# A change to a kernel

A Trainium2 kernel in raw Bass. Each change is traced through the code before it is run; then its result is given, and at the end why.

## The inputs

From the reference program:

~~~python
D_MODEL = 1024
BATCH = 1
SEQ = 256
DEPTH = 2
HEAD_DIM = 64
N_FOX = 6
N_DSA = 5
N_SB = 5
N_IDX_HEADS = 8
IDX_DIM = 64
TOPK_MAX = 256
N_MEM = 256
N_CA_HEADS = 4
CA_HEAD_DIM = 128
D_FF = 2816
ROPE_THETA = 10000.0
Q_BLOCK = 128
NORM_EPS = 1e-6
N_BRANCH = 3
HALF_STEP = 0.5
FGATE_BIAS_OFFSET = 3.0
FOX_W = N_FOX * HEAD_DIM
DSA_W = N_DSA * HEAD_DIM
SB_W = N_SB * HEAD_DIM
CA_W = N_CA_HEADS * CA_HEAD_DIM
IN_SPLITS = (3 * FOX_W, N_FOX, 3 * DSA_W, N_IDX_HEADS * IDX_DIM, IDX_DIM, N_IDX_HEADS, 3 * SB_W, N_BRANCH * D_MODEL)
D_IN = 3 * FOX_W + N_FOX + 3 * DSA_W + N_IDX_HEADS * IDX_DIM + IDX_DIM + N_IDX_HEADS + 3 * SB_W + N_BRANCH * D_MODEL
MIX_WIDTH = D_MODEL
SSD_HEADS = 8
SSD_HEAD_DIM = 64
SSD_INNER = SSD_HEADS * SSD_HEAD_DIM
SSD_GROUPS = 2
SSD_STATE = 128
SSD_CONV = 4
SSD_CHUNK = 256
SSD_XBC = SSD_INNER + 2 * SSD_GROUPS * SSD_STATE
SC_HEADS = 4
SC_HEAD_DIM = 64
SC_WIDTH = SC_HEADS * SC_HEAD_DIM
SC_CONV = 3
NSA_HEADS = 4
NSA_HEAD_DIM = 64
def setup_inputs(seed=0):
    out = dict(first_inputs(seed))
    for name, value in second_inputs(seed + 1).items():
        if name != "x":
            out[name + "_2"] = value
    return out
def setup_inputs(seed=0):
    import zlib
    import numpy as np
    out = dict(_drawn_inputs(seed))
    spreads = {}
    factors = {'ca_norm': 6.855,
     'mem_norm': 6.093,
     'ssd_d_2': 5.052,
     'ssd_norm_w_2': 3.205,
     'cmp_k_pos_2': 64.0,
     'cmp_v_pos_2': 28.475,
     'ffn_norm_w_2': 3.147,
     'ffn_conv_b_2': 3.199,
     'final_norm_w_2': 8.691,
     'ffn2_norm': 3.374}
    for name, (base, spread) in spreads.items():
        noise = np.random.default_rng([zlib.crc32(name.encode()), seed]).standard_normal(out[name].shape)
        drawn = base * np.exp(spread * noise) if base else spread * noise
        out[name] = jnp.asarray(drawn.astype(out[name].dtype))
    for name, factor in factors.items():
        out[name] = (out[name] * factor).astype(out[name].dtype)
    return out
~~~

## The kernel

This version passes the check below. Parts that the changes do not touch are left out, as marked.

~~~python
import numpy as np
import concourse.bass as bass
from concourse import mybir
import itertools
from contextlib import ExitStack
F32 = mybir.dt.float32
I32 = mybir.dt.int32
ALU = mybir.AluOpType
ACT = mybir.ActivationFunctionType
AX = mybir.AxisListType
P = 128
D = 1024
S = 256
T = S // P
C = D // P
# ... lines 16 to 26 left out
N_J = 11
# ... lines 28 to 59 left out
    half = HD // 2
# ... lines 61 to 97 left out
class Banks:
    def __init__(self, n, where):
        self.n, self.where, self.queue = n, where, [(b, None) for b in range(4)]
    def count(self, entries):
        for i in range(entries):
# ... lines 103 to 108 stand in the diff
    def take(self, kind, releaser="dve_released"):
        b, _ = self.queue.pop(0)
        self.queue.append((b, releaser))
# ... lines 112 to 121 left out
        self.queue = [(b, r) for b, r in self.queue if b < 4]
# ... lines 123 to 125 left out
        self.queue = [(b, None) for b, _ in self.queue]
    def released(self, name="dve_released"):
        return self.n.value(name) + sum(r == name for _, r in self.queue)
def build(nc, io, out, plan, found):
    const_at, _ = constants()
    n_const = sum(w for _, w in const_at.values())
    ctx = ExitStack()
    with ctx:
        ctx.enter_context(nc.allow_non_contiguous_dma(reason="a few broadcast vectors"))
        def sb(name, shape, dt=F32):
            return ctx.enter_context(nc.sbuf_tensor(name, shape, dt))
        ring = [sb(f"ring{r}", [P, SLOT]) for r in range(RING)]
        xT = sb("xT", [P, C, S])
        xg = sb("xg", [P, C, S])
        hT = sb("hT", [P, C, S])
        memN = sb("memN", [P, C, S])
        rbc = sb("rbc", [P, S])
# ... lines 143 to 151 left out
        rows1 = sb("rows1", [P, P])
# ... lines 153 to 156 left out
        b4 = sb("b4", [P, 4, S])
# ... lines 158 to 160 left out
        bank = [ctx.enter_context(nc.psum_tensor(f"bank{i}", [P, 512], F32)) for i in range(8)]
# ... lines 162 to 164 left out
        ident = K("ident")
# ... lines 166 to 223 left out
        final_gain, out_rows = ca(D), ca(T, D)
# ... lines 225 to 246 left out
        sem = {name: ctx.enter_context(nc.semaphore(name)) for name in (
            [f"weights_in{r}" for r in range(RING)]
            + ["ident_in", "x_in0", "x_in1", "consts_in",
               "gains_in", "rows1_in", "rows2_in", "bcast_in",
               "positions_in", "mem_in",
               "down_used",
# ... lines 253 to 287 left out
        def seen(engine, kind):
            i = seen_at.get((engine, kind), 0)
            seen_at[engine, kind] = i + 1
            return bank[where[kind][i]]
# ... lines 292 to 309 left out
        SLOTS2C = [X2[2:4], X2[4:6], X2[6:8]]
        SLOTS2Z = [Z2[0:2], Z2[2:4]]
# ... lines 312 to 325 stand in the diff
            return gains[:, 16 * i + 8 * l + c:16 * i + 8 * l + c + 1]
        def gain2(l, at, c=0):
# ... lines 328 to 356 left out
        class Loader:
            def __init__(self, sp, n):
                self.sp, self.n, self.g, self.used = sp, n, 0, [None] * RING
            def slot(self, used_by):
                last = self.used.pop(0)
                self.used.append(used_by)
                if last:
                    self.sp.wait_ge(sem[last[0]], self.n(*last))
# ... lines 365 to 372 left out
            def down(self, w, l, rows, order=None):
                slots = -(-rows // (2 * P))
                tail = slots - tail_of(slots)
                for k in range(slots):
                    r = self.slot(("down_used", 1) if k < tail else ("acc_done", 4 if k == tail else 0))
                    v = ring[r][:, :].rearrange("p (c n) -> p c n", n=D)
                    first = P * order[2 * k] if order else 2 * P * k
# ... lines 380 to 416 left out
        def _(sp):
# ... lines 418 to 457 left out
            for l in range(DEPTH):
# ... lines 459 to 463 left out
                for half in range(2):
                    r = ld.slot(("cmp_done", 1))
                    v = ring[r][:, :].rearrange("p (j n) -> p j n", n=P)
                    for p0, w in ((0, "cmp_k_w1_2"), (HD, "cmp_v_w1_2")):
                        sp.dma_start(v[p0:p0 + HD, :, :],
# ... lines 469 to 472 left out
                for tiles in SLOTS2Z:
# ... lines 474 to 483 stand in the diff
        def of(g):
# ... lines 485 to 499 left out
        def _(pe):
            n = Counts()
            banks = Banks(n, where)
            slots = Slots(n)
            def free(kind, releaser="dve_released"):
                last = banks.oldest()
                if last:
                    pe.wait_ge(sem[last[0]], last[1])
                return bank[banks.take(kind, releaser)]
            def acc(m):
                return bank[4 + m // 2][:, (m % 2) * S:(m % 2 + 1) * S]
            def up(b, view, a, width, src, first=False, tile=None):
                for k in range(C):
                    if tile is not None and k == C // 2:
                        norm_step(tile - 0.5)
                    if first and k % 2 == 0:
                        pe.wait_ge(sem["xg_ready"], n("xg_ready"))
# ... lines 517 to 526 left out
            def norm_step(tile):
# ... lines 528 to 536 left out
                elif tile == factors_at:
# ... lines 538 to 542 left out
                    for src, a in ((rstd, 0), (rstd2, S)) if two else ((rstd, 0),):
                        for t in range(T):
                            mm = pe.matmul(bank[5][:, a + t * P:a + (t + 1) * P], src[:, t:t + 1].to_broadcast([P, P]),
                                           ident, start=True, stop=True)
# ... lines 547 to 549 left out
            late = [False]
# ... lines 551 to 587 left out
            def down(src, chunks, ready, last_rows=P):
                d = Down(src, range(chunks), last_rows)
                n_slots = -(-chunks // 2)
                first = 2 * (n_slots - tail_of(n_slots))
# ... lines 592 to 616 left out
            def gate_tiles(count):
                for _ in range(count // 2):
# ... lines 619 to 621 left out
                    for j in range(2):
                        b = free("gate_done", "act_released")
                        up(b, view, j * P, P, hT).then_inc(sem["gate_done"], 1)
# ... lines 625 to 651 left out
            def vec_turn(f):
                if f in (16, 18):
# ... lines 654 to 656 left out
                    for g in range(4):
                        mm = pe.transpose(b[:, g * P:(g + 1) * P], rows2[:, l, g, :], ident)
# ... lines 659 to 670 stand in the diff
                pe.wait_ge(sem["t_ready"], n("t_ready"))
                for f in range(EARLY_S, N_F):
                    slots.next(2)
                    a11, a12, a21, a22 = blocks_up(slots.r)
                    i = len(sum_slots)
                    s1, s2, s3, s4 = sums_of(i, P, 4)
                    ra, rb, rc = (bank[k][:, 0:P] for k in SETS[f % 2])
# ... lines 678 to 684 stand in the diff
                              (a22, t4, ra, 4, False)), snap0)
                    n("snapped", 4)
                    sum_slots.append((slots.loaded, ("product_done", n("product_done", 7)), (slots.r, None)))
                    if between:
                        between(f)
                down_s(PASS, lambda: pe.wait_ge(sem["gu_ready"], gu0 + N_F - 1))
# ... lines 691 to 694 left out
            def products(seven, snap0):
                for a, b_, out_, snap, start in seven:
                    if snap:
                        pe.wait_ge(sem["snapped"], snap0 + snap)
# ... lines 699 to 701 left out
                    mm.then_inc(sem["product_done"], 1)
            def ffn2_s():
                gu0, gate0, snap0 = n.value("gu_ready"), n.value("gate_ready"), n.value("snapped")
                for p, f in enumerate(ORDER2[:EARLY2]):
# ... lines 706 to 708 left out
                    for half in range(2 if f < 21 else 1):
                        b = free("up_done")
                        up(b, view, half * P, P, xg, first=(p == 0 and half == 0)).then_inc(sem["up_done"], 1)
                        norm_step(2 * p + half)
                pe.wait_ge(sem["t_ready"], n("t_ready"))
                for q in range(len(ORDER2) - EARLY2):
# ... lines 715 to 718 left out
                    ra, rb, rc = (bank[k][:, 0:P] for k in SETS[1 - q % 2])
# ... lines 720 to 722 left out
                    if q == 1:
                        pe.wait_ge(sem["dve_released"], banks.released())
                    if q >= 2:
                        pe.wait_ge(sem["gate_ready"], gate0 + EARLY2 + q - 1)
                        pe.wait_ge(sem["snapped"], snap0 + 5 * (q - 1))
# ... lines 728 to 733 left out
                    pe.wait_ge(sem["gate_ready"], gate0 + len(ORDER2) - tiles)
                    pe.wait_ge(sem["snapped"], snap0 + 5 * (last_ - tiles))
                down_s(PASS2, lambda: read(1), lambda: read(0), lambda: pe.wait_ge(sem["gu_ready"], gu0 + len(ORDER2)),
                       ALONE)
# ... lines 738 to 742 left out
            def down_s(passes, first_banks, second_banks=None, all_gu=None, alone=()):
                tg0, pairs_ = n.value("tg_ready"), passes[-1][-1] + 1
                for half in range(2):
# ... lines 746 to 749 left out
                    for js in passes:
                        view, _ = slots.next(2 + 2 * len(alone) if js == passes[-1] else 2)
# ... lines 752 to 758 left out
                        def product(name, where_, part, k):
                            j = js[k]
                            moving = dict(P1=guT[:, 2 * j, 0:P], P2=guT[:, 2 * j + 1, 0:P], P3=guT[:, 2 * j + 1, P:S],
                                          P4=Tg[:, j, 3, :], P5=Tg[:, j, 0, :], P6=Tg[:, j, 1, :], P7=Tg[:, j, 2, :])[name]
                            for m in range(2):
                                mm = pe.matmul(bank[4 * half + where_][:, S * part + P * m:S * part + P * (m + 1)],
                                               stat[name][:, k, P * m:P * (m + 1)], moving,
                                               start=(j == 0 and part == 0 and m == 0), stop=(j == pairs_ - 1),
                                               skip_group_check=True)
                            return mm
# ... lines 769 to 809 left out
                            last[i].then_inc(sem["attn_done"], 1)
# ... lines 811 to 828 left out
                pe.matmul(b[:, S + 8:S + 16], incl, lf[:, 1, :], start=False, stop=True).then_inc(sem["attn_done"], 1)
# ... lines 830 to 833 left out
                pe.wait_ge(sem["dve_released"], banks.released() - T)
# ... lines 835 to 847 left out
                      .then_inc(sem["attn_done"], 1)
# ... lines 849 to 856 left out
                        .then_inc(sem["attn_done"], 1)
# ... lines 858 to 882 left out
                        .then_inc(sem["attn_done"], 1)
# ... lines 884 to 899 left out
                        .then_inc(sem["attn_done"], 1)
# ... lines 901 to 913 left out
                        pe.wait_ge(sem["dve_released"], outputs_kept)
# ... lines 915 to 947 left out
                    pe.wait_ge(sem["dve_released"], queries - 2 + 2 * i)
# ... lines 949 to 954 left out
                        mm.then_inc(sem["attn_done"], 1)
# ... lines 956 to 972 left out
                    mm.then_inc(sem["attn_done"], 1)
                weighed = banks.released() - CA_H
                down(coT, CA_H, lambda k: (sem["dve_released"], weighed + k + 1))
            def mixer2():
                def tiles_of(slots_, kind="proj_done", releaser="dve_released"):
                    for tiles in slots_:
# ... lines 979 to 981 left out
                        for j, (name, i, _) in enumerate(tiles):
                            early = name == "sc" and i < 4
# ... lines 984 to 998 left out
                                mm.then_inc(sem["attn_done"], 1)
# ... lines 1000 to 1011 left out
                pe.wait_ge(sem["dve_released"], banks.released() - 2)
# ... lines 1013 to 1045 left out
                          start=True, stop=True).then_inc(sem["attn_done"], 1)
                for h in range(SSD_H):
                    b = free("attn_done")
                    spread_row(b[:, 0:S], h, 32 * (h % 4), 32, S, True, True).then_inc(sem["attn_done"], 1)
                tiles_of(SLOTS2C[2:3])
                pe.wait_ge(sem["dve_released"], banks.released() - 2)
# ... lines 1052 to 1058 left out
                            mm.then_inc(sem["attn_done"], 1)
# ... lines 1060 to 1065 left out
                    mm.then_inc(sem["attn_done"], 1)
# ... lines 1067 to 1071 left out
                      .then_inc(sem["attn_done"], 1)
# ... lines 1073 to 1078 left out
                                   for h in (2 * i, 2 * i + 1)]).then_inc(sem["attn_done"], 1)
# ... lines 1080 to 1092 left out
                pe.wait_ge(sem["act_released"], banks.released("act_released"))
# ... lines 1094 to 1099 left out
                        .then_inc(sem["attn_done"], 1)
# ... lines 1101 to 1106 left out
                mm.then_inc(sem["attn_done"], 1)
# ... lines 1108 to 1111 left out
                for t in range(T):
                    mm = pe.matmul(b[:, t * P:(t + 1) * P], rstd[:, t:t + 1].to_broadcast([P, P]), ident,
                                   start=True, stop=True)
                mm.then_inc(sem["attn_done"], 1)
                out_.chunk(3)
                scaled = n.value("operand_ready")
                out_.tail(4, lambda k: (sem["operand_ready"], scaled + k - 3))
# ... lines 1119 to 1129 stand in the diff
                    for t in range(T):
                        mm = pe.transpose(acc(m)[:, t * P:(t + 1) * P], x_in[:, t, m * P:(m + 1) * P], ident)
                mm.then_inc(sem["acc_done"], 1)
                n("acc_done")
            pe.wait_ge(sem["rows1_in"], 16 * 5)
# ... lines 1135 to 1141 stand in the diff
                late[0] = True
                proj(UP1)
                for cols in TOK1:
                    tokens(len(cols), sum(w for _, w, _ in cols), hT)
# ... lines 1146 to 1154 left out
            for half in range(2):
                for k in range(2):
                    pe.wait_ge(sem["xg_ready"], n("xg_ready"))
# ... lines 1158 to 1162 left out
                    mm.then_inc(sem["attn_done"], 1)
            norm_step(0)
        @block.scalar
        def _(act):
# ... lines 1167 to 1169 left out
            def norm(order=range(4), two=False):
                for k in order:
                    act.wait_ge(sem["x_ready"], n("x_ready"))
                    ins = act.activation(hT[:, 2 * k:2 * k + 2, :], xT[:, 2 * k:2 * k + 2, :], ACT.Square)
                    for j in range(2 if two else 0):
                        ins = act.activation((a4, b4)[k // 2][:, 2 * (k % 2) + j, :], xT[:, 2 * k + j, :], ACT.Square,
                                             scale=gains[:, 80 + 2 * k + j:81 + 2 * k + j])
                    ins.then_inc(sem["sq_done"], 1)
# ... lines 1178 to 1235 left out
            def ffn_s(between=None):
                def sigmoid(f):
                    act.wait_ge(sem["gate_ready"], n("gate_ready"))
                    act.activation(e4[:, f % 4, :], a4[:, f % 4, :], ACT.Sigmoid).then_inc(sem["gate_sigmoid"], 1)
                for f in range(EARLY_S):
                    if f < EARLY_S - 1:
                        sigmoid(f)
                    n("up_done", 2)
                    seen("act", "up_done")
                    seen("act", "up_done")
                for f in range(EARLY_S, N_F):
                    ra, _, rc = (bank[k][:, 0:P] for k in SETS[f % 2])
                    keep = snaps[f % 2]
                    p0 = n.value("product_done")
                    for k, (product, src) in enumerate(((1, ra), (2, rc), (3, ra), (5, ra))):
                        if k == 3:
                            sigmoid(f - 1)
                        act.wait_ge(sem["product_done"], p0 + product)
                        act.activation(keep[:, k, :], src, ACT.Copy).then_inc(sem["snapped"], 1)
# ... lines 1255 to 1258 left out
            def ffn2_s(l):
# ... lines 1260 to 1263 left out
                def gate_tap(p):
                    act.wait_ge(sem["gate_ready"], n("gate_ready"))
                    first_tap(e4[:, p % 4, :], a4[:, p % 4, :], p, 0).then_inc(sem["gate_tapped"], 1)
                def up_part(p, tap):
                    if tap == 2:
                        first_tap(ups[:, p % 4, :], b4[:, p % 4, :], p, 1)
                        return
                    c = 66 + 44 * tap + 22 + ORDER2[p]
                    if tap == 1:
                        act.wait_ge(sem["up_convolved"], n.value("up_convolved"))
                        n("up_convolved")
                    act.activation(up_parts[:, tap, :], b4[:, p % 4, :], ACT.Copy, scale=vecs2[:, l, c:c + 1])                       .then_inc(sem["up_tapped"], 1)
                def silu(p):
                    w = min(P, D_FF2 - ORDER2[p] * P)
                    act.wait_ge(sem["conv_done"], n("conv_done"))
# ... lines 1279 to 1298 stand in the diff
                    keep = snaps[p % 2]
                    p0 = n.value("product_done")
                    def snap(k, product, src):
                        if p < len(ORDER2):
# ... lines 1303 to 1312 stand in the diff
                    if q:
                        up_part(p - 1, 1)
                        up_part(p - 1, 0)
                    snap(3, 5, ra)
                    silu(p - 1)
                    if p < len(ORDER2):
                        act.wait_ge(sem["product_done"], p0 + 7)
                        act.activation(b4[:, p % 4, 0:P], ra, ACT.Copy).then_inc(sem["snapped"], 1)
# ... lines 1321 to 1335 left out
            def loads2(l, part):
# ... lines 1337 to 1344 left out
                elif part < 5:
                    tap = part - 1
# ... lines 1347 to 1360 left out
                else:
                    b0 = 16 + 24 * l
                    load(bcast[:, b0:b0 + 8], io["ssd_dt_bias_2"][l].partition_broadcast(P), "bcast_in")
                    load(bcast[:, b0 + 8:b0 + 16], io["ssd_a_log_2"][l].partition_broadcast(P), "bcast_in")
# ... lines 1365 to 1371 stand in the diff
                    act.wait_ge(sem["sin_in"], n("sin_in"))
# ... lines 1373 to 1391 left out
                    act.wait_ge(sem["attn_done"], n("attn_done"))
# ... lines 1393 to 1408 left out
                for j in range(2):
                    for t in range(T):
                        act.wait_ge(sem["gate_done"], n("gate_done"))
                        act.activation(cv[:, t, 2 * P * j:2 * P * (j + 1)], seen("act", "gate_done")[:, 0:2 * P],
                                       ACT.Copy).then_inc(sem["act_released"], 1)
# ... lines 1414 to 1455 left out
        def _(pool):
# ... lines 1457 to 1479 left out
            def turned_sums(js):
# ... lines 1481 to 1487 stand in the diff
                if l == 0:
                    power(mem_rstd[:, :], mem_ms[:, :], 2, "mem_rstd_done")
                turned_sums(range(4, N_J))
                for _ in range(3):
# ... lines 1492 to 1495 left out
            def ffn2_s(l):
                gu0, snap0 = n.value("gu_ready"), n.value("snapped")
                def taps(p):
# ... lines 1499 to 1502 left out
                    pool.wait_ge(sem["up_tapped"], n("up_tapped"))
# ... lines 1504 to 1510 stand in the diff
                    keep = snaps[p % 2]
                    pool.tensor_tensor(b4[:, p % 4, P:S], keep[:, 3, :], keep[:, 1, :], ALU.add)\
                        .then_inc(sem["up_summed"], 1)
                    if due[0][0] <= p - 3:
                        at, j = due.pop(0)
                        pool.wait_ge(sem["gu_ready"], gu0 + at + 1)
# ... lines 1517 to 1519 left out
                for at, j in due:
                    pool.wait_ge(sem["gu_ready"], gu0 + at + 1)
# ... lines 1522 to 1532 left out
        def _(v):
            n = Counts()
            def ts(out_, in_, s1, s2, op0, op1=None):
                if op1 is None:
                    return v.tensor_scalar(out_, in_, s1, None, op0=op0)
                return v.tensor_scalar(out_, in_, s1, s2, op0=op0, op1=op1)
            def tt(out_, a, b, op):
                return v.tensor_tensor(out_, a, b, op)
            def stt(out_, in0, s, in1, op0, op1):
                return v.scalar_tensor_tensor(out_, in0, s, in1, op0=op0, op1=op1)
# ... lines 1543 to 1546 left out
            def boundary(kind, gained, scale=1.0):
                def add_squares(k):
                    v.wait_ge(sem["sq_done"], n("sq_done"))
                    if k:
                        tt(hT[:, 0:2, :], hT[:, 0:2, :], hT[:, 2 * k:2 * k + 2, :], ALU.add)
                        v.drain()
                for k in range(4):
                    xs = xT[:, 2 * k:2 * k + 2, :]
# ... lines 1555 to 1564 stand in the diff
                        .then_inc(sem["xg_ready"], 1)
                    if k:
                        add_squares(k - 1)
                add_squares(3)
                tt(hT[:, 0, :], hT[:, 0, :], hT[:, 1, :], ALU.add).then_inc(sem["sums_ready"], 1)
            def two_factors():
# ... lines 1571 to 1576 left out
                ts(ms[:, :], rstd2[:, :], 1.0 / D, EPS, ALU.mult, ALU.add).then_inc(sem["ms_done"], 1)
# ... lines 1578 to 1580 left out
                v.tensor_copy(topw[:, 0, :], bank[5][:, 0:S])
                v.tensor_copy(rbc[:, :], bank[5][:, S:2 * S])
                v.drain()
# ... lines 1584 to 1591 stand in the diff
            def normed(factors=row_factors):
                factors()
                for k in range(2):
                    tt(hT[:, 4 * k:4 * k + 4, :], xg[:, 4 * k:4 * k + 4, :], spread(4), ALU.mult)\
# ... lines 1596 to 1601 left out
            def rope_angles(part):
# ... lines 1603 to 1620 left out
                else:
                    ts(ang, ang, 3.1415925, -3.1415925, ALU.min, ALU.max).then_inc(sem["sin_in"], 1)
                v.drain()
            ROPE_AT = {8: 0, 9: 1, 12: 2, 13: 3, 18: 4, 19: 5, 20: 6}
            def mem_work(f):
                if f == 8:
                    v.wait_ge(sem["mem_squared"], n("mem_squared", T))
                    ts(mem_ms[:, :], mem_ss[:, :], 1.0 / D, EPS, ALU.mult, ALU.add).then_inc(sem["ms_done"], 1)
# ... lines 1629 to 1654 left out
            def make_sums():
                i = made[0]
                made[0] += 1
                loaded, _, (r, js) = sum_slots[i]
                if i >= 3:
                    v.wait_ge(sem[sum_slots[i - 3][1][0]], sum_slots[i - 3][1][1])
                v.wait_ge(sem[loaded[0]], loaded[1])
                a11, a12, a21, a22 = blocks_up(r) if js is None else blocks_down(r, js)
                s1, s2, s3, s4 = sums_of(i, P, 4) if js is None else sums_of(i, S, js)
                tt(s1, a21, a22, ALU.add)
                tt(s3, a11, a21, ALU.subtract)
                v.drain()
                tt(s2, s1, a11, ALU.subtract)
                v.drain()
                tt(s4, a12, s2, ALU.subtract).then_inc(sem["sums_made"], 1)
            def turn_h():
                for k in range(2):
                    tt(hT[:, 4 * k:4 * k + 4, :], xg[:, 4 * k:4 * k + 4, :], spread(4), ALU.mult)
                v.drain()
                b11, b12, b21, b22 = hT[:, 0:4, 0:P], hT[:, 0:4, P:S], hT[:, 4:8, 0:P], hT[:, 4:8, P:S]
                t1, t2, t3, t4 = (Th[:, k, :, :] for k in range(4))
                tt(t1, b12, b11, ALU.subtract)
                tt(t3, b22, b12, ALU.subtract)
                v.drain()
                tt(t2, b22, t1, ALU.subtract)
# ... lines 1680 to 1704 stand in the diff
                    keep = snaps[f % 2]
                    p0, k0 = n.value("product_done"), n.value("snapped")
                    v.wait_ge(sem["snapped"], k0 + 3)
                    v.wait_ge(sem["product_done"], p0 + 4)
                    tt(a4[:, j, P:S], keep[:, 2, :], rc, ALU.add)
                    v.wait_ge(sem["product_done"], p0 + 6)
                    tt(a4[:, j, 0:P], keep[:, 0, :], rb, ALU.add).then_inc(sem["gate_ready"], 1)
                    make_sums()
                    v.wait_ge(sem["snapped"], k0 + 4)
# ... lines 1714 to 1718 left out
                    v.wait_ge(sem["product_done"], p0 + 7)
                    tt(guT[:, f, 0:P], a4[:, j, 0:P], ra, ALU.mult).then_inc(sem["gu_ready"], 1)
# ... lines 1721 to 1724 left out
            def boundary_s(kind, gained, scale, rope=False, alone=False, last_products=None):
                squares_at = {0: (), 2: (2,), 1: (1,), 3: (3,)} if alone else {0: (2,), 2: (), 3: (3,), 1: (1,)}
                def add_squares(k):
                    v.wait_ge(sem["sq_done"], n("sq_done"))
                    for first in squares_at[k]:
                        if first:
                            tt(hT[:, 0:2, :], hT[:, 0:2, :], hT[:, 2 * first:2 * first + 2, :], ALU.add)
                            if kind == "two":
                                q = (a4, b4)[first // 2][:, 2 * (first % 2):2 * (first % 2) + 2, :]
                                tt(a4[:, 0:2, :], a4[:, 0:2, :], q, ALU.add)
                            v.drain()
                def half(p):
                    def product(where_, part):
                        return bank[4 * p + where_][:, S * part:S * (part + 1)].rearrange("p (m s) -> p m s", s=P)
# ... lines 1739 to 1759 left out
                        ins.then_inc(sem["x_ready"], 1)
# ... lines 1761 to 1764 left out
                    stt(x11, p2, scale, x11, ALU.mult, ALU.add).then_inc(sem["x_ready"], 1)
                    if alone:
                        stt(x22, product(3, 1), scale, x22, ALU.mult, ALU.add).then_inc(sem["x_ready"], 1)
# ... lines 1768 to 1770 left out
                        v.drain().then_inc(sem["xg_ready"], 2)
# ... lines 1772 to 1775 left out
                            .then_inc(sem["xg_ready"], 1)
# ... lines 1777 to 1795 left out
                tt(hT[:, 0, :], hT[:, 0, :], hT[:, 1, :], ALU.add).then_inc(sem["sums_ready"], 1)
            def col(l, c):
                return vecs2[:, l, c:c + 1]
            def ffn2_s(l):
                def raw(p):
                    v.wait_ge(sem["up_done"], n("up_done"))
                    tt(a4[:, p % 4, :], seen("dve", "up_done")[:, 0:S], rbc[:, :], ALU.mult)\
                        .then_inc(sem["dve_released"], 1)
                    v.drain().then_inc(sem["gate_ready"], 1)
                    if ORDER2[p] < 21:
                        v.wait_ge(sem["up_done"], n("up_done"))
                        tt(b4[:, p % 4, :], seen("dve", "up_done")[:, 0:S], rbc[:, :], ALU.mult)\
                            .then_inc(sem["dve_released"], 1)
                        v.drain().then_inc(sem["up_raw"], 1)
                def conv(p):
                    d, src, c = e4[:, p % 4, :], a4[:, p % 4, :], 66 + ORDER2[p]
                    v.wait_ge(sem["gate_tapped"], n("gate_tapped"))
                    stt(d[:, 1:S], src[:, 0:S - 1], col(l, c + 44), d[:, 1:S], ALU.mult, ALU.add)
                    v.drain()
                    stt(d[:, 2:S], src[:, 0:S - 2], col(l, c), d[:, 2:S], ALU.mult, ALU.add).then_inc(sem["conv_done"], 1)
                def product(p):
                    f = ORDER2[p]
                    w = min(P, D_FF2 - f * P)
                    v.wait_ge(sem["silu_done"], n("silu_done"))
                    if w == P:
                        v.wait_ge(sem["up_convolved"], n("up_convolved"))
                        up_ = ups[:, p % 4, :]
                    else:
# ... lines 1824 to 1846 stand in the diff
                    keep = snaps[p % 2]
                    p0, k0 = n.value("product_done"), n.value("snapped")
                    v.wait_ge(sem["snapped"], k0 + 3)
                    v.wait_ge(sem["product_done"], p0 + 4)
                    tt(a4[:, j, P:S], keep[:, 2, :], rc, ALU.add)
                    v.wait_ge(sem["product_done"], p0 + 6)
                    tt(a4[:, j, 0:P], keep[:, 0, :], rb, ALU.add).then_inc(sem["gate_ready"], 1)
# ... lines 1854 to 1865 left out
                tt(a4[0:w, 0, :], b[0:w, 0:S], rope[0:w, blk, 0, :], ALU.mult).then_inc(sem["dve_released"], 1)
# ... lines 1867 to 1888 left out
            def less_max(p, t, heads, w):
# ... lines 1890 to 1892 left out
                ts(m, m, -1.0, None, ALU.mult).then_inc(sem["exp_in"], 1)
# ... lines 1894 to 1900 left out
                    v.wait_ge(sem["attn_done"], n("attn_done"))
# ... lines 1902 to 1904 left out
                    v.tensor_copy(d[p0:p1, :], b[p0:p1, 0:S]).then_inc(sem["dve_released"], 1)
# ... lines 1906 to 1913 left out
                 .then_inc(sem["dve_released"], 1)
            def place1(name, i, w, b, early):
                dst = DEST1[name][0:w, i, :]
                scale = HD ** -0.5 if name in ("fq", "sq") else 1.0
# ... lines 1918 to 1921 left out
                ins.then_inc(sem["dve_released"], 1)
# ... lines 1923 to 1933 left out
                        ins.then_inc(sem["dve_released"], 1)
                v.drain()
                for h in range(N_SB):
                    v.wait_ge(sem["attn_done"], n("attn_done"))
# ... lines 1938 to 1960 left out
                    v.wait_ge(sem["attn_done"], n("attn_done"))
                    tt(zS[:, h, :], seen("dve", "attn_done")[:, 0:TRI], lbS[:, h, :], ALU.add)\
                        .then_inc(sem["dve_released"], 1)
                v.drain().then_inc(sem["exp_in"], 1)
                v.wait_ge(sem["attn_done"], n("attn_done"))
# ... lines 1966 to 1972 left out
                        v.wait_ge(sem["attn_done"], n("attn_done"))
# ... lines 1974 to 1977 left out
                        ins.then_inc(sem["dve_released"], 1)
# ... lines 1979 to 1983 left out
                        v.wait_ge(sem["attn_done"], n("attn_done"))
# ... lines 1985 to 1987 left out
                            .then_inc(sem["dve_released"], 1)
# ... lines 1989 to 2020 left out
                        v.wait_ge(sem["attn_done"], n("attn_done"))
# ... lines 2022 to 2025 left out
                            .then_inc(sem["dve_released"], 1)
# ... lines 2027 to 2044 left out
                            .then_inc(sem["dve_released"], 1)
# ... lines 2046 to 2060 left out
                        v.wait_ge(sem["attn_done"], n("attn_done"))
                        ts(csc[:, t, 2 * i:2 * i + 2, :], seen("dve", "attn_done")[:, :].rearrange("p (h k) -> p h k", h=2),
                           P ** -0.5, None, ALU.mult).then_inc(sem["dve_released"], 1)
# ... lines 2064 to 2101 left out
                    ins.then_inc(sem["dve_released"], 1)
# ... lines 2103 to 2137 left out
                            v.wait_ge(sem["attn_done"], n("attn_done"))
# ... lines 2139 to 2141 left out
                                .then_inc(sem["dve_released"], 1)
# ... lines 2143 to 2162 left out
                v.wait_ge(sem["attn_done"], n("attn_done"))
                b = seen("dve", "attn_done")
                v.tensor_copy(hid[:, :, :], b[:, 0:32].rearrange("p (i n) -> p i n", n=16)).then_inc(sem["dve_released"], 1)
# ... lines 2166 to 2172 left out
                v.wait_ge(sem["attn_done"], n("attn_done"))
# ... lines 2174 to 2180 left out
                v.wait_ge(sem["attn_done"], n("attn_done"))
# ... lines 2182 to 2344 left out
~~~

## The check

Each version is built for the chip and then run in the instruction-level simulator with its race detector on. The run must end, and the outputs must be finite and agree with the reference within bounds. A version can fail by a data race, a semaphore race, a deadlock, NaN or inf, wrong values, a read of memory that it has not written, or a refusal by the build. The simulator fills memory that was never written with NaN and refuses most reads of bytes that still belong to an earlier tile.

## Change 1, to the kernel above

~~~diff
--- before.py
+++ after.py
@@ -103,6 +103,9 @@
             b, last = self.queue[i]
             if isinstance(last, str):
                 self.queue[i] = (b, (last, self.n(last)))
+    def first(self, these):
+        self.count(len(self.queue))
+        self.queue.sort(key=lambda entry: entry[0] not in these)
     def oldest(self):
         self.count(1)
         return self.queue[0][1]
@@ -312,14 +315,14 @@
         OUT2 = (4, 5, 6, 7, 0, 1, 2, 3)
         TOK2 = [(Z_DT, 8, 0), (Z_VS, HD, 8), (Z_VW, HD, 8 + HD), (Z_NG, 12, 8 + 2 * HD)]
         EARLY = 4
-        EARLY_S = 3
+        EARLY_S = 2
         N_F = D_FF // P
         SETS = ((4, 2, 3), (5, 6, 7))
         PASS = ((0,), (1, 2), (3, 4), (5, 6), (7, 8), (9, 10))
         PASS2 = ((0,), (1, 2), (3, 4), (5, 6), (7, 8), (9,))
         ALONE = ((20, P), (21, D_FF2 % P))
-        ORDER2 = (0, 1, 2, 3, 21) + tuple(range(4, 21))
-        EARLY2 = 5
+        ORDER2 = (0, 1, 21) + tuple(range(2, 21))
+        EARLY2 = 3
         DOWN_P = (("P1", 0, 0), ("P6", 0, 1), ("P7", 1, 0), ("P4", 1, 1), ("P5", 2, 0), ("P3", 2, 1), ("P2", 3, 0))
         def gain(name, l, c=0):
             i = ("ffn1", "mix", "ca", "mem", "ffn2").index(name)
@@ -474,10 +477,13 @@
                     ld.cols(io["w_in_2"], l, tile_parts(tiles), ("gate_done", len(tiles)))
                 ld.down(io["w_out_2"], l, D, OUT2)
                 ld.ffn2_s(io["ffn_w_up_2"], io["ffn_w_down_2"], l)
-            for t in range(T):
-                sp.wait_ge(sem["out_ready"], T + t + 1)
-                sp.dma_start(out[0, t * P:(t + 1) * P, :], out_rows[:, t, :]).then_inc(sem["out_stored"], 16)
-            sp.wait_ge(sem["out_stored"], 16 * T)
+            for half in range(2):
+                for t in range(T):
+                    sp.wait_ge(sem["out_ready"], T * half + t + 1)
+                    o, r = (w.rearrange("p (a h n) -> p a h n", h=2, n=S)
+                            for w in (out[0, t * P:(t + 1) * P, :], out_rows[:, t, :]))
+                    sp.dma_start(o[:, :, half, :], r[:, :, half, :]).then_inc(sem["out_stored"], 16)
+            sp.wait_ge(sem["out_stored"], 2 * 16 * T)
         def sharing(heads):
             groups = [(h, h + 2) for h in range(heads) if h % 4 < 2]
             return [tuple(h for h in g if h < heads) for g in groups]
@@ -659,12 +665,13 @@
                     mm.then_inc(sem["turn_done"], 1)
             def ffn_s(between=None):
                 gu0 = n.value("gu_ready")
+                banks.first(SETS[0][1:])
                 for f in range(EARLY_S):
                     view, loaded = slots.next(2)
                     view = view.rearrange("p (c n) -> p c n", n=S)
                     pe.wait_ge(*loaded)
                     for half in range(2):
-                        b = free("up_done", "gu_ready" if half else "dve_released")
+                        b = free("up_done")
                         up(b, view, half * P, P, xg, first=(f == 0 and half == 0), tile=2 * f + half)\
                             .then_inc(sem["up_done"], 1)
                         norm_step(2 * f + half)
@@ -678,7 +685,8 @@
                     b11, b12, b21, b22 = hT[:, 0:4, 0:P], hT[:, 0:4, P:S], hT[:, 4:8, 0:P], hT[:, 4:8, P:S]
                     t1, t2, t3, t4 = (Th[:, k, :, :] for k in range(4))
                     pe.wait_ge(sem["sums_made"], i + 1)
-                    pe.wait_ge(sem["gu_ready"], gu0 + f - 1)
+                    if f > EARLY_S:
+                        pe.wait_ge(sem["gu_ready"], gu0 + f - 1)
                     snap0 = n.value("snapped")
                     products(((a11, b11, ra, 0, True), (s1, t1, rc, 0, True), (s2, t2, ra, 1, False),
                               (s4, b22, rc, 2, False), (s3, t3, ra, 3, False), (a12, b21, rb, 0, True),
@@ -1119,11 +1127,10 @@
                 n("operand_ready", 4)
             layer = [0]
             pe.wait_ge(sem["ident_in"], 16)
+            pe.wait_ge(sem["gains_in"], 16)
+            b = free("attn_done")
+            pe.transpose(b[:, 0:16], rows1[0:16, :], ident[0:16, 0:16]).then_inc(sem["attn_done"], 1)
             for k in range(4):
-                if k == 2:
-                    pe.wait_ge(sem["gains_in"], 16)
-                    b = free("attn_done")
-                    pe.transpose(b[:, 0:16], rows1[0:16, :], ident[0:16, 0:16]).then_inc(sem["attn_done"], 1)
                 if k % 2 == 0:
                     pe.wait_ge(sem[f"x_in{k // 2}"], 16)
                 for m in (2 * k, 2 * k + 1):
@@ -1135,7 +1142,7 @@
             b = free("attn_done")
             pe.transpose(b[:, 0:P], rows1[:, :], ident).then_inc(sem["attn_done"], 1)
             for l in range(DEPTH):
-                late[0] = l > 0
+                late[0] = True
                 ffn_s(mem_turn if l == 0 else None)
                 if l == 0:
                     pe.wait_ge(sem["consts_in"], 16)
@@ -1279,20 +1286,15 @@
                     act.activation(a4[0:w, p % 4, :], e4[0:w, p % 4, :], ACT.Silu).then_inc(sem["silu_done"], 1)
                     if w < P:
                         act.activation(b4[0:w, p % 4, :], e4[w:2 * w, p % 4, :], ACT.Copy).then_inc(sem["up_moved"], 1)
-                for p in range(EARLY2):
+                for p in range(EARLY2 - 1):
                     gate_tap(p)
-                    if ORDER2[p] < 21:
-                        act.wait_ge(sem["up_raw"], n("up_raw"))
-                        for tap in (2, 1, 0):
-                            up_part(p, tap)
-                        n("up_done", 2)
-                        seen("act", "up_done")
-                        seen("act", "up_done")
-                    else:
-                        n("up_done")
-                        seen("act", "up_done")
-                    if p:
-                        silu(p - 1)
+                    act.wait_ge(sem["up_raw"], n("up_raw"))
+                    for tap in (2, 1, 0):
+                        up_part(p, tap)
+                for _ in range(2 * EARLY2 - 1):
+                    n("up_done")
+                    seen("act", "up_done")
+                silu(0)
                 for p in range(EARLY2, len(ORDER2) + 1):
                     q = p - EARLY2
                     ra, _, rc = (bank[k][:, 0:P] for k in SETS[1 - q % 2])
@@ -1303,10 +1305,11 @@
                             act.wait_ge(sem["product_done"], p0 + product)
                             act.activation(keep[:, k, :], src, ACT.Copy).then_inc(sem["snapped"], 1)
                     snap(0, 1, ra)
-                    if q:
-                        gate_tap(p - 1)
+                    gate_tap(p - 1)
                     snap(1, 2, rc)
-                    if q:
+                    if q == 0:
+                        silu(p - 2)
+                    else:
                         act.wait_ge(sem["up_summed"], n("up_summed"))
                         up_part(p - 1, 2)
                     snap(2, 3, ra)
@@ -1365,7 +1368,11 @@
                     dv = io["ssd_d_2"][l].rearrange("(i two) -> two i", two=2)
                     for k in range(2):
                         load(bcast[HD * k:HD * (k + 1), b0 + 16:b0 + 20], dv[k].partition_broadcast(HD), "bcast_in")
-            norm()
+            for k in range(4):
+                act.wait_ge(sem["x_ready"], n("x_ready"))
+                b = bank[4 + k][:, :].rearrange("p (c s) -> p c s", s=S)
+                act.activation(xT[:, 2 * k:2 * k + 2, :], b, ACT.Copy)
+                act.activation(hT[:, 2 * k:2 * k + 2, :], b, ACT.Square).then_inc(sem["sq_done"], 1)
             for l in range(DEPTH):
                 ffn_s(mem_squares if l == 0 else None)
                 if l == 0:
@@ -1481,7 +1488,7 @@
                 for j in js:
                     pool.wait_ge(sem["gu_ready"], n("gu_ready", 2))
                     turned_sum(j)
-                    n("snapped", 4 * 19 if j == N_J - 1 else 0)
+                    n("snapped", 4 * (N_F - EARLY_S) if j == N_J - 1 else 0)
             for l in range(DEPTH):
                 power(rstd[:, :], ms[:, :], 2)
                 turned_sums(range(4))
@@ -1504,7 +1511,7 @@
                     pool.tensor_tensor(d[:, 2:S], d[:, 2:S], up_parts[:, 0, 0:S - 2], ALU.add)                        .then_inc(sem["up_convolved"], 1)
                 for p in range(EARLY2 - 1):
                     taps(p)
-                due = [(2 * j + 1 if j < 2 else 2 * j + 2, j) for j in range(PASS2[-1][-1] + 1)]
+                due = [(ORDER2.index(2 * j + 1), j) for j in range(PASS2[-1][-1] + 1)]
                 for p in range(EARLY2, len(ORDER2)):
                     q = p - EARLY2
                     pool.wait_ge(sem["snapped"], snap0 + 5 * q + 4)
@@ -1555,10 +1562,14 @@
                     b = bank[4 + k][:, :].rearrange("p (c s) -> p c s", s=S)
                     v.wait_ge(sem["acc_done"], n("acc_done"))
                     if kind == "turned":
-                        ins = v.tensor_copy(xs, b)
-                    else:
-                        ins = stt(xs, b, scale, xs, ALU.mult, ALU.add)
-                    ins.then_inc(sem["x_ready"], 1)
+                        ts(xg[:, 2 * k, :], b[:, 0, :], gained(2 * k), None, ALU.mult)
+                        ts(xg[:, 2 * k + 1, :], b[:, 1, :], gained(2 * k + 1), None, ALU.mult)\
+                            .then_inc(sem["xg_ready"], 1)
+                        v.drain().then_inc(sem["x_ready"], 1)
+                        if k:
+                            add_squares(k - 1)
+                        continue
+                    stt(xs, b, scale, xs, ALU.mult, ALU.add).then_inc(sem["x_ready"], 1)
                     v.drain()
                     ts(xg[:, 2 * k, :], xT[:, 2 * k, :], gained(2 * k), None, ALU.mult)
                     ts(xg[:, 2 * k + 1, :], xT[:, 2 * k + 1, :], gained(2 * k + 1), None, ALU.mult)\
@@ -1584,8 +1595,10 @@
             def row_means():
                 v.wait_ge(sem["mean_summed"], n("mean_summed"))
                 ts(ms[:, :], bank[4][:, 0:T], 1.0 / D, EPS, ALU.mult, ALU.add).then_inc(sem["ms_done"], 1)
-            def row_factors():
+            def row_factors(between=None):
                 row_means()
+                if between:
+                    between()
                 v.wait_ge(sem["rstd_spread"], n("rstd_spread"))
                 v.tensor_copy(rbc[:, :], bank[5][:, 0:S])
                 v.drain()
@@ -1680,25 +1693,28 @@
                 v.drain()
                 tt(t4, b21, t2, ALU.subtract).then_inc(sem["t_ready"], 1)
             def ffn_s(between=None):
-                def early(f):
+                def early_read(f):
                     j = f % 4
                     v.wait_ge(sem["up_done"], n("up_done"))
                     tt(a4[:, j, :], seen("dve", "up_done")[:, 0:S], rbc[:, :], ALU.mult)\
                         .then_inc(sem["dve_released"], 1)
                     v.drain().then_inc(sem["gate_ready"], 1)
                     v.wait_ge(sem["up_done"], n("up_done"))
-                    tt(b4[:, j, :], seen("dve", "up_done")[:, 0:S], rbc[:, :], ALU.mult)
+                    tt(b4[:, j, :], seen("dve", "up_done")[:, 0:S], rbc[:, :], ALU.mult)\
+                        .then_inc(sem["dve_released"], 1)
+                def early(f):
+                    j = f % 4
                     v.wait_ge(sem["gate_sigmoid"], n("gate_sigmoid"))
                     tt(a4[:, j, :], a4[:, j, :], e4[:, j, :], ALU.mult)
                     v.drain()
                     tt(guT[:, f, :], a4[:, j, :], b4[:, j, :], ALU.mult).then_inc(sem["gu_ready"], 1)
-                row_factors()
+                row_factors(make_sums)
+                early_read(0)
+                turn_h()
                 early(0)
-                turn_h()
-                make_sums()
+                early_read(1)
                 early(1)
                 make_sums()
-                early(2)
                 for f in range(EARLY_S, N_F):
                     j = f % 4
                     ra, rb, rc = (bank[k][:, 0:P] for k in SETS[f % 2])
@@ -1824,23 +1840,16 @@
                         v.wait_ge(sem["up_moved"], n("up_moved"))
                         up_ = b4[0:w, p % 4, :]
                     tt(guT[0:w, f, :], a4[0:w, p % 4, :], up_, ALU.mult).then_inc(sem["gu_ready"], 1)
-                row_factors()
+                row_factors(make_sums)
                 raw(0)
                 turn_h()
                 raw(1)
                 conv(0)
+                raw(2)
+                conv(1)
                 make_sums()
-                raw(2)
                 product(0)
-                conv(1)
-                raw(3)
-                product(1)
                 conv(2)
-                make_sums()
-                raw(4)
-                product(2)
-                conv(3)
-                conv(4)
                 for p in range(EARLY2, len(ORDER2)):
                     j, q = p % 4, p - EARLY2
                     _, rb, rc = (bank[k][:, 0:P] for k in SETS[1 - q % 2])
~~~

### Trace

1. The hunks, in order.
- `Banks.first` counts all pending entries and sorts the queue.
- `EARLY_S` goes 3 to 2, `EARLY2` 5 to 3, and tile 21 moves to position 2 of `ORDER2`.
- The output DMA is split by `half`: `out_ready`, `out_stored`, `out_rows`.
- PE `ffn_s`: banks 2 and 3 come first, all releases are `dve_released`, and the `gu_ready` wait is skipped at f = 2.
- The gains transpose moves ahead of the x transposes, and `late[0]` is True in layer 0.
- ACT `ffn2_s`: shorter preamble, with `gate_tap` and `silu` moved into q = 0.
- The ACT prologue copies and squares from banks 4 to 7.
- Pool: `snapped` count and `due` positions.
- DVE: turned boundary, `row_factors(between)`, and new early sequences in `ffn_s` and `ffn2_s`.

2. `first((2,3))`: the sort key is False for 2 and 3, so they lead. `self.count(len(self.queue))` runs before the sort, while the queue is still in release order, so each entry gets its own count. In layer 0, after the two `attn_done` takes, the queue is 2,3,0,1. Four up tiles take 2,3,0,1, each waiting for its own earlier release. The stable sort preserves counted values.

3. Is f = 2 safe without its `gu_ready` wait? `SETS[0]` is banks 4,2,3. The first two tiles are in 2 and 3 in either order. `early_read(0)` reads both, then `turn_h` drains twice before its last instruction raises `t_ready`. PE waits for `t_ready` before the loop. Bank 4 was read by `row_means`, earlier on DVE. Banks 2, 3 and 4 are all closed by `t_ready`.

4. f = 3 uses 5,6,7. Bank 5 is read by the `rbc` copy, which is drained before `turn_h`. PE also waits `gu0 + 2`. f = 4 waits `gu0 + 3`, so f = 2's final read of bank 4 is done. At f = 21 the wait is `gu0 + 20`, which covers f = 19 on the same set. The rotation holds.

5. Can the new order deadlock? ACT does `sigmoid(0)`, then at f = 2 three snaps, then `sigmoid(1)`. DVE does `make_sums`, the `rbc` copy, `early_read(0)`, `turn_h`, `early(0)`, `early_read(1)`, `early(1)`. `early(1)` waits for `sigmoid(1)`, which waits for product 3 of f = 2. That product needs `sums_made` 1 and `t_ready`, both raised earlier on DVE. `early_read(1)` raises `gate_ready` before `early(1)` waits. No cycle.

6. `make_sums` now precedes the wait for `rstd_spread`. `row_means` has already raised `ms_done`, so the spread does not depend on the sums. The load it waits for follows slots released by PE work that does not need `rbc`. The ring's full release list is left out, but the printed part gives no loop back to DVE.

7. DVE hazards: b4[:,0] is written in `early_read(0)` and read in `early(0)` after `turn_h`'s drains. b4[:,1] is followed by `early(1)`'s drain before `guT`. a4 is drained before `gate_ready`. The Trainium skill warns that a same-engine read after write is not safe unaided; every such pair here has a drain.

8. Counts: sums made are 2 + 20 in the product loop's frame, against 2 + 19, matching one more product tile. Pool now counts 4*(22-2) = 80 snaps, matching ACT's four per f over 20 tiles. `gu_ready` still rises 22 times. PE's own end-of-phase count of `gu_ready` is in left-out lines. The queue formerly counted some of these increments, so that line matters, but nothing printed shows it wrong.

9. Layer 0 `late[0] = True`: `norm_step` now gets tiles 0 to 3 and halves between. `factors_at` is in left-out lines and stays open.

10. Turned boundary: DVE reads bank 4+k twice, raises `xg_ready`, then `v.drain().then_inc(sem["x_ready"], 1)`. ACT waits for `x_ready` before reading the bank. The Trainium skill (PSUM page) makes two engines reading one bank and quadrant together a collision; the drain's increment separates them here. DVE is meanwhile on the next bank. The Square raises `sq_done` behind the Copy on ACT's FIFO, and DVE waits for all four before `sums_ready`, which gates later writes of banks 4 and 5. xT is thus complete before the next boundary. ACT reads of PSUM and fp32 writes to SBUF are legal.

11. Gains transpose: `attn_done` is raised before any `acc_done`. Both early `attn_done` takes keep their mutual order, so `seen` yields the same banks 0 and 1. Waiting for `gains_in` first needs an input DMA.

12. `ffn2_s`: early positions are tiles 0, 1, 21, hence 5 up tiles, matching `2 * EARLY2 - 1` = 5 on ACT. The q = 0 products use banks 5,6,7, released by `t_ready`; q = 1 waits for every `dve_released` before banks 4,2,3. At q = 2 the waits are `gate0 + 4` and `snap0 + 5`, which are tile p = 3's gate and its five snaps.

13. ACT against DVE: ACT does tap 0, tap 1, `silu(0)`, snap 0 of p = 3, `gate_tap(2)`, snap 1, `silu(1)`, snap 2, snap 3, `silu(2)`. DVE does conv 0, raw 2, conv 1, `make_sums`, `product(0)`, conv 2. conv 2 needs `gate_tap(2)`, which needs product 1 of p = 3; that needs the sums from `row_factors` and `t_ready`. `silu(1)` needs the second `conv_done`, already raised. No cycle. The loop's product line is left out; the old preamble left products 3 and 4 at p = 5, the new leaves 1 and 2 at p = 3, the same lag.

14. Slots modulo 4: tile 21 uses slot 2. `silu(2)` moves its second half into b4[0:w,2]; slot 2 is next written at p = 6, well after that product's lag. Pool `taps` runs for p = 0,1, the full-width ones.

15. `due`: j = 0 gives 1, j = 1 gives 4, j = 2 gives 6, j = 9 gives 20. Waiting `at + 1` products covers tiles 2j and 2j+1. At p = 4, 1 <= 1 fires and waits for two products, which DVE reaches in p = 3's trip. Correct and live.

16. Output: waits are 1,2 for half 0 and 3,4 for half 1; the total remains 2T = 4. The view selects columns 0-255 and 512-767 for half 0, matching chunks 0,1,4,5 of a `boundary_s` half. The final store waits for 64, four DMAs of 16. The writers are left out, but the increment total agrees with the old waits of 3 and 4.

17. Weighing: all printed dependencies close. The riskiest new access is ACT's read of banks 4 to 7 beside DVE, closed by the drain carrying `x_ready`; next is f = 2 writing banks 2 and 3, closed by `t_ready`. The remaining doubt lies in the left-out `norm_step` threshold and PE's `gu_ready` bookkeeping. The forecast is a pass.

Verdict before the run: it passes the check (chance of passing: 71 in 100).

### Result

The version passed the check. It also gave the right result on a Trainium2 chip.

## Why change 1 passed

A near version failed with a data race:

~~~text
PsumBankConflict: PSUM bank conflict (core 0): PE WRITE(bank2) and the earlier DVE READ(bank2) both use PSUM bank 2, partitions 0-31, and nothing orders them: the earlier instruction is DVE instruction #247 and engine PE is only synchronized with DVE instructions through #244.
Prior Instruction I-14669 : DVE TensorTensor wait:S[product_done]>=139 out=[dt.float32@a4_set+256:[[1024, 128], [1, 128]]] in=[dt.float32@topw_set:[[512, 128], [1, 128]], dt.float32@bank2_set:[[512, 128], [1, 128]]] op=AluOpType.add  update:S[gate_ready]++1
[cut]
~~~

From that version to this one (the hunks that bear on the fault; one other is left out):

~~~diff
--- before.py
+++ after.py
@@ -104,4 +104,7 @@
             if isinstance(last, str):
                 self.queue[i] = (b, (last, self.n(last)))
+    def first(self, these):
+        self.count(len(self.queue))
+        self.queue.sort(key=lambda entry: entry[0] not in these)
     def oldest(self):
         self.count(1)
@@ -663,4 +666,5 @@
             def ffn_s(between=None):
                 gu0 = n.value("gu_ready")
+                banks.first(SETS[0][1:])
                 for f in range(EARLY_S):
                     view, loaded = slots.next(2)
@@ -668,5 +672,5 @@
                     pe.wait_ge(*loaded)
                     for half in range(2):
-                        b = free("up_done", "gu_ready" if half else "dve_released")
+                        b = free("up_done")
                         up(b, view, half * P, P, xg, first=(f == 0 and half == 0), tile=2 * f + half)\
                             .then_inc(sem["up_done"], 1)
@@ -678,5 +682,5 @@
                     i = len(sum_slots)
                     s1, s2, s3, s4 = sums_of(i, P, 4)
-                    ra, rb, rc = (bank[k][:, 0:P] for k in SETS[1 - f % 2])
+                    ra, rb, rc = (bank[k][:, 0:P] for k in SETS[f % 2])
                     b11, b12, b21, b22 = hT[:, 0:4, 0:P], hT[:, 0:4, P:S], hT[:, 4:8, 0:P], hT[:, 4:8, P:S]
                     t1, t2, t3, t4 = (Th[:, k, :, :] for k in range(4))
@@ -1248,5 +1252,5 @@
                     seen("act", "up_done")
                 for f in range(EARLY_S, N_F):
-                    ra, _, rc = (bank[k][:, 0:P] for k in SETS[1 - f % 2])
+                    ra, _, rc = (bank[k][:, 0:P] for k in SETS[f % 2])
                     keep = snaps[f % 2]
                     p0 = n.value("product_done")
@@ -1697,5 +1701,8 @@
                     v.drain().then_inc(sem["gate_ready"], 1)
                     v.wait_ge(sem["up_done"], n("up_done"))
-                    tt(b4[:, j, :], seen("dve", "up_done")[:, 0:S], rbc[:, :], ALU.mult)
+                    tt(b4[:, j, :], seen("dve", "up_done")[:, 0:S], rbc[:, :], ALU.mult)\
+                        .then_inc(sem["dve_released"], 1)
+                def early(f):
+                    j = f % 4
                     v.wait_ge(sem["gate_sigmoid"], n("gate_sigmoid"))
                     tt(a4[:, j, :], a4[:, j, :], e4[:, j, :], ALU.mult)
@@ -1703,11 +1710,13 @@
                     tt(guT[:, f, :], a4[:, j, :], b4[:, j, :], ALU.mult).then_inc(sem["gu_ready"], 1)
                 row_factors(make_sums)
+                early_read(0)
                 turn_h()
                 early(0)
+                early_read(1)
                 early(1)
                 make_sums()
                 for f in range(EARLY_S, N_F):
                     j = f % 4
-                    ra, rb, rc = (bank[k][:, 0:P] for k in SETS[1 - f % 2])
+                    ra, rb, rc = (bank[k][:, 0:P] for k in SETS[f % 2])
                     keep = snaps[f % 2]
                     p0, k0 = n.value("product_done"), n.value("snapped")
~~~

The easiest place to break was the handover from the last product tile to `down_s`. PE waits there only for `gu0 + N_F - 1`, that is 21 products, tiles 0 to 20. Tile 21 may still be unread, and half 0 of `down_s` writes banks 0 to 3 through `bank[4 * half + where_]`.

`SETS[f % 2]` puts tile 21 on (5, 6, 7). The last user of (4, 2, 3) is tile 20, whose final read raises the 21st `gu_ready`.

The near version used `SETS[1 - f % 2]`, so tile 21 had bank 2 as `rb`. The message fits: `product_done>=139` is 7 * 19 + 6, the twentieth product tile, f = 21, and `a4_set+256` is j = 1. That `tt` raises only `gate_ready`, which the printed `ffn_s` handover does not await. The PE write is likely P5 (`"P5", 2, 0`), since the message cuts it off.

Keeping this parity with `EARLY_S = 2` sends f = 2 to (4, 2, 3). `banks.first(SETS[0][1:])` therefore gives banks 2 and 3 to tile 0, and `early_read(0)` reads both before `turn_h` raises `t_ready`. The rule that two engines must be ordered on one bank and quadrant comes from the message and from the Trainium skill's PSUM page.

The trace in hindsight. The forecast was right. Steps 2 to 4 closed the loop's entry and its rotation, but no step compared tile 21's banks with the first writes of `down_s`, where the near version failed.

Step 2 is false in "each waiting for its own earlier release": in layer 0 banks 2 and 3 carry `None`, so the first two tiles wait for no release. Step 3 is false in "drains twice": `turn_h` drains three times before its last instruction.

Steps 6, 8, 9, 13, 15 and 16 rested partly on left-out lines: the ring's releases, PE's `gu_ready` count, `factors_at`, DVE's product trip and the output writers. The pass and the right result on the chip settle these doubts for this version as run.

To carry over. When a change alters how many tiles precede a loop that alternates PSUM bank sets, check both ends: the last reads before the first trip's set, and the last trip's set against the next phase's first writes and the exact count it waits for.
